# A change to a kernel

A Trainium2 kernel in Tile for eight cores. Each change is traced through the code before it is run; then its result is given, and at the end why.

## The inputs

From the reference program:

~~~python
D_MODEL = 1024
BATCH = 1
SEQ = 256
DEPTH = 2
N_MIXERS = 2
N_MEM = 256
HEAD_DIM = 64
MIX_WIDTH = D_MODEL
MEM_HEADS = 4
MEM_WIDTH = MEM_HEADS * HEAD_DIM
TOK_WIDTH = MIX_WIDTH - MEM_WIDTH
DIFF_HEADS = TOK_WIDTH // (2 * HEAD_DIM)
DIFF_V_DIM = 2 * HEAD_DIM
DIFF_WIDTH = DIFF_HEADS * DIFF_V_DIM
QK_A = DIFF_HEADS * 2 * HEAD_DIM
WIN_Q_HEADS = TOK_WIDTH // HEAD_DIM
WIN_GROUP = 3
WIN_KV_HEADS = WIN_Q_HEADS // WIN_GROUP
WIN_Q_WIDTH = WIN_Q_HEADS * HEAD_DIM
WIN_KV_WIDTH = WIN_KV_HEADS * HEAD_DIM
WIN_WIDTH = WIN_Q_WIDTH
WINDOW = 128
BLOCK = 128
D_FF = 2816
A_IN = 2 * QK_A + DIFF_WIDTH + MEM_WIDTH
B_IN = WIN_Q_WIDTH + 2 * WIN_KV_WIDTH + MEM_WIDTH
N_A = (DEPTH + 1) // 2
N_B = DEPTH // 2
DN_ALPHA = (2 * DEPTH) ** 0.25
DN_BETA = (8 * DEPTH) ** -0.25
LN_EPS = 1e-5
NEG = -1e30
kernel_name = 'hybrid_diffattn_swa_gqa_memory_macaron_deepnorm'
~~~

The reference program's inputs, by name, type and shape, before any split over the cores:

~~~text
x: bfloat16 [1, 256, 1024]
mem: bfloat16 [1, 256, 1024]
ffn1_w13: bfloat16 [2, 1024, 5632]
ffn1_w2: bfloat16 [2, 2816, 1024]
ln1_g: bfloat16 [2, 1024]
ln1_b: bfloat16 [2, 1024]
w_mem_kv: bfloat16 [2, 1024, 512]
w_out: bfloat16 [2, 1024, 1024]
ln2_g: bfloat16 [2, 1024]
ln2_b: bfloat16 [2, 1024]
ffn2_w13: bfloat16 [2, 1024, 5632]
ffn2_w2: bfloat16 [2, 2816, 1024]
ln3_g: bfloat16 [2, 1024]
ln3_b: bfloat16 [2, 1024]
a_w_in: bfloat16 [1, 1024, 2560]
a_lambda_q1: bfloat16 [1, 64]
a_lambda_k1: bfloat16 [1, 64]
a_lambda_q2: bfloat16 [1, 64]
a_lambda_k2: bfloat16 [1, 64]
a_subln_g: bfloat16 [1, 128]
b_w_in: bfloat16 [1, 1024, 1536]
b_sink: bfloat16 [1, 12]
~~~

## The kernel

This version passes the check below.

~~~python
import math
import numpy as np
import ml_dtypes
import concourse.bass as bass
from concourse import mybir
ALU = mybir.AluOpType
AF = mybir.ActivationFunctionType
BF = mybir.dt.bfloat16
F32 = mybir.dt.float32
FR = mybir.dt.float32r
HF = mybir.dt.float16
I32 = mybir.dt.int32
PE = mybir.EngineType.PE
D = 1024
FF = 2816
FS = FF // 8
ALPHA = 4.0 ** 0.25
EPS = 1e-5
EPS_LN = EPS / (ALPHA * ALPHA)
NEG = -1e30
G8 = [list(range(8))]
def input_shard_spec():
    ax = ("core_a", "core_b", "hbm")
    return {"ffn1_w2": (None, ax, None), "ffn2_w2": (None, ax, None), "w_out": (None, ax, None)}
def _slopes(n):
    return 2.0 ** (-8.0 * np.arange(1, n + 1) / n)
def _const_table():
    t = np.zeros((8, 128, 8), np.float32)
    sa, sb = _slopes(6), _slopes(12)
    for c in range(8):
        unit = c < 6
        t[c, :, 0] = 1.0 if unit else 0.0
        t[c, :, 1] = 0.0 if unit else 1.0
        t[c, :, 2] = -8.0 * sa[c] if unit else 0.0
        t[c, :, 3] = -8.0 * sb[2 * c] if unit else 0.0
        t[c, :, 4] = -8.0 * sb[2 * c + 1] if unit else 0.0
        t[c, :, 5] = NEG if unit else 0.0
        t[c, :, 6] = EPS if unit else 1.0
    return t
def kernel(tc, ins, outs):
    nc = tc.nc
    ve, sc, gp, sy = nc.vector, nc.scalar, nc.gpsimd, nc.sync
    last = {}
    class pe:
        @staticmethod
        def matmul(*a, **k):
            last["pe"] = nc.tensor.matmul(*a, **k)
        @staticmethod
        def transpose(*a, **k):
            last["pe"] = nc.tensor.transpose(*a, **k)
    pid = nc.partition_id()
    is_mem = (pid + 2) // 8
    ctab = nc.inline_tensor(_const_table(), name="core_table")
    ident_d = nc.inline_tensor(np.eye(128).astype(ml_dtypes.bfloat16), name="ident_tab")
    from contextlib import ExitStack
    sc.preload_act_table_set("exp_and_others")
    es = ExitStack()
    with es:
        wp = es.enter_context(tc.sbuf_pool(name="w", bufs=1))
        wk = es.enter_context(tc.sbuf_pool(name="wk", bufs=2))
        pp = es.enter_context(tc.psum_pool(name="pp", bufs=1))
        def T(shape, dt, name):
            return wp.tile(shape, dt, name=name)
        es.enter_context(tc.manual_schedule())
        def dep(ins_, key):
            tc.add_manual_dep(ins_.ins, last[key].ins.name, mybir.DependencyInfo(mybir.DependencyClass.Sync, mybir.DependencyReason.DATA), reason="pace")
        x_nat = wp.tile([128, 2, D], BF, name="x_nat", tag="nat", bufs=1)
        sy.dma_start(out=x_nat[:, 0, :], in_=ins["x"][0, 0:128, :])
        ident = T([128, 128], BF, "ident")
        sc.dma_start(out=ident[:], in_=ident_d[:, :])
        cst = T([128, 8], F32, "cst")
        rows = T([128, 128], BF, "rows")
        lamv = T([128, 4, 64], BF, "lamv")
        sinkt = T([128, 16], BF, "sinkt")
        w13 = {}
        w2 = {}
        def load_ffn(l, n, kp):
            src = ins[f"ffn{n}_w13"]
            t = wp.tile([128, 8, 768], BF, name=f"w13_{l}{n}", tag="w13", bufs=3)
            gp.memset(t[:, :, 352:384], 0.0)
            gp.memset(t[:, :, 736:768], 0.0)
            w13[l, n] = t
            u = wp.tile([128, 3, D], BF, name=f"w2_{l}{n}", tag="w2", bufs=3)
            w2[l, n] = u
            for k0 in range(0, 8, kp):
                for j in range(2):
                    s = src[l, 128 * k0:128 * (k0 + kp), bass.ds(pid * FS + j * FF, FS)]
                    yield sy.dma_start(out=t[:, k0:k0 + kp, 384 * j:384 * j + FS], in_=s.rearrange("(k p) f -> p k f", p=128))
            s = ins[f"ffn{n}_w2"]
            yield sy.dma_start(out=u[:, 0:2, :], in_=s[l, 0:256, :].rearrange("(k p) d -> p k d", p=128))
            yield sy.dma_start(out=u[0:96, 2, :], in_=s[l, 256:352, :])
        def cols(src2d, off, n, out):
            return sy.dma_start(out=out, in_=src2d[:, bass.ds(off, n)].rearrange("(k p) f -> p k f", p=128))
        for _ in load_ffn(0, 1, 2):
            pass
        sy.dma_start(out=x_nat[:, 1, :], in_=ins["x"][0, 128:256, :])
        gb_names = ["ln1_g", "ln2_g", "ln3_g", "ln1_b", "ln2_b", "ln3_b"]
        gp.memset(rows[:], 0.0)
        for i, nm in enumerate(gb_names):
            sy.dma_start(out=rows[16 * i:16 * i + 16, :], in_=ins[nm][:, :].rearrange("l (c p) -> (l c) p", p=128))
        sy.dma_start(out=rows[96:97, :], in_=ins["a_subln_g"][:, :])
        sy.dma_start(out=cst[:], in_=ctab[bass.ds(pid, 1), :, :].rearrange("o p f -> (o p) f"))
        wb, wob = {}, {}
        def load_mix(l):
            par = pid % 2
            src = ins["a_w_in" if l == 0 else "b_w_in"][0]
            q = wp.tile([128, 8, 128], BF, name=f"wq{l}", tag="wq", bufs=2)
            kv = [wp.tile([128, 8, 128], BF, name=f"w{c}{l}", tag=f"w{c}", bufs=2) for c in "kv"]
            wob[l] = wp.tile([128, D], BF, name=f"wob{l}", tag="wob", bufs=2)
            wb[l] = (q, *kv)
            offs = (pid * 128 + 768, pid * 128 + 1536) if l == 0 else ((pid // 3) * 128 + 768, (pid // 3) * 128 + 1024)
            with tc.If(pid < 6) as br:
                for t, o in zip(kv, offs):
                    cols(src, o, 128, t[:])
            with br.Else():
                for t, o in zip(kv, (par * 128, par * 128 + 256)):
                    cols(ins["w_mem_kv"][l], o, 128, t[:])
            yield None
            yield cols(src, pid * 128 + is_mem * (1536 if l == 0 else 512), 128, q[:])
            yield sy.dma_start(out=wob[l][:], in_=ins["w_out"][l, :, :])
        def conv_mix(l):
            a = [pid % 3 // 2, ((pid + pid // 6) % 3 + 1) // 2]
            q, *kv = wb[l]
            ts = [q]
            for t in kv:
                n = wp.tile([128, 8, 128], BF, name="wx", bufs=2)
                for s in range(2):
                    gp.tensor_copy(n[:, :, 64 * s:64 * s + 64], t[:, :, bass.ds(a[s] * 64, 64)])
                ts.append(n)
            wb[l] = ts
        mem_nat = T([128, 2, D], BF, "mem_nat")
        for h in range(2):
            sy.dma_start(out=mem_nat[:, h, :], in_=ins["mem"][0, 128 * h:128 * h + 128, :])
        for _ in load_mix(0):
            pass
        for i, nm in enumerate(["a_lambda_q1", "a_lambda_k1", "a_lambda_q2", "a_lambda_k2"]):
            sy.dma_start(out=lamv[:, i, :], in_=ins[nm][0:1, :].broadcast_to([128, 64]))
        gp.memset(sinkt[:], NEG)
        sy.dma_start(out=sinkt[:, 0:12], in_=ins["b_sink"][0:1, :].broadcast_to([128, 12]))
        def later():
            yield from load_ffn(0, 2, 4)
            yield from load_ffn(1, 1, 4)
            yield from load_mix(1)
            yield from load_ffn(1, 2, 4)
        later_it = later()
        def bulk(n):
            for _ in range(n):
                d = next(later_it, 0)
                if d not in (0, None) and "pe" in last:
                    dep(d, "pe")
        identh = T([128, 128], HF, "identh")
        onef = T([128, 128], F32, "onef")
        ones = T([128, 128], FR, "ones")
        ones128 = T([128, 128], FR, "ones128")
        dist = T([128, 2, 256], F32, "dist")
        biasA = T([128, 2, 256], F32, "biasA")
        biasB = [T([128, 2, 256], F32, f"biasB{s}") for s in range(2)]
        def consts1():
            gp.memset(onef[:], 1.0)
            gp.tensor_copy(identh[:], ident[:])
            ve.tensor_scalar(ones[:], onef[:], 1.0 / 1024.0, None, ALU.mult)
            ve.tensor_scalar(ones128[:], onef[:], 1.0 / 128.0, None, ALU.mult)
            gp.iota(dist[:], pattern=[[128, 2], [-1, 256]], base=0, channel_multiplier=1, allow_small_or_imprecise_dtypes=True)
            ve.scalar_tensor_tensor(dist[:], dist[:], -1.0, dist[:], ALU.mult, ALU.max)
            for l in range(2):
                for b in range(2):
                    gp.memset(vm[l, b][:], 0.0)
                    gp.tensor_copy(v01[l, b][:], vm[l, b][:])
        def consts2():
            ve.tensor_scalar(biasA[:], dist[:], cst[:, 2:3], None, ALU.mult)
        def consts3():
            maskw = wk.tile([128, 2, 256], F32, name="maskw", tag="Sb", bufs=2)
            ve.tensor_scalar(maskw[:], dist[:], 128.5, cst[:, 5:6], ALU.is_gt, ALU.mult)
            for s in range(2):
                ve.scalar_tensor_tensor(biasB[s][:], dist[:], cst[:, 3 + s:4 + s], maskw[:], ALU.mult, ALU.add)
        def PS(shape, dt, tag, bufs):
            return pp.tile(shape, dt, name=tag, tag=tag, bufs=bufs)
        xT0 = [T([128, 8, 128], BF, f"xT{h}") for h in range(2)]
        xor_cur = [T([128, 16, 8], BF, f"xo_i{h}") for h in range(2)]
        def x_T(h):
            ps = PS([128, 8, 128], BF, "y", 2)
            for k in range(8):
                pe.transpose(ps[:, k, :], x_nat[:, h, 128 * k:128 * k + 128], ident[:])
            (ve.tensor_copy if h == 0 else sc.copy)(xT0[h][:], ps[:])
            ve.tensor_copy(xor_cur[h][:].rearrange("p t m -> p m t"), xT0[h][:, :, bass.ds(pid * 16, 16)])
            yield
        gb = T([128, 97], F32, "gb")
        def prep_gb():
            gbps = PS([128, 97], BF, "m", 1)
            pe.transpose(gbps[:], rows[0:97, :], ident[0:97, 0:97])
            ve.tensor_copy(gb[:], gbps[:])
        def g_of(n, l):
            return gb[:, (n - 1) * 16 + l * 8:(n - 1) * 16 + l * 8 + 8]
        def b_of(n, l):
            return gb[:, 48 + (n - 1) * 16 + l * 8:48 + (n - 1) * 16 + l * 8 + 8]
        gA = T([128, 1], F32, "gA")
        nls = T([128, 1], F32, "nls")
        nsink = T([128, 2], F32, "nsink")
        psink = T([128, 2], F32, "psink")
        memT = T([128, 8, 256], BF, "memT")
        def prep_small():
            lam_init = 0.8 - 0.6 * math.exp(0.0)
            ve.tensor_scalar(gA[:], gb[:, 96:97], 1.0 - lam_init, None, ALU.mult)
            ve.tensor_scalar(gA[:], gA[:], cst[:, 0:1], cst[:, 1:2], ALU.mult, ALU.add)
            lp = T([128, 2, 64], F32, "lp")
            lsum = T([128, 2], F32, "lsum")
            lamt = T([128, 1], F32, "lamt")
            for i in range(2):
                ve.tensor_tensor(lp[:, i, :], lamv[:, 2 * i, :], lamv[:, 2 * i + 1, :], ALU.mult)
            ve.tensor_reduce(lsum[:], lp[:], mybir.AxisListType.X, ALU.add)
            lex = T([128, 2], F32, "lex")
            sc.activation(lex[:], lsum[:], AF.Exp)
            ve.tensor_tensor(lamt[:], lex[:, 1:2], lex[:, 0:1], ALU.subtract)
            ve.tensor_scalar(lamt[:], lamt[:], lam_init, None, ALU.subtract)
            ve.tensor_tensor(nls[:], lamt[:], cst[:, 0:1], ALU.mult)
            ve.tensor_copy(psink[:], sinkt[:, bass.ds(pid * 2, 2)])
            ve.tensor_scalar(nsink[:], psink[:], -1.0, None, ALU.mult)
        def prep_mem():
            for h in range(2):
                ps = PS([128, 8, 128], BF, "y", 2)
                for k in range(8):
                    pe.transpose(ps[:, k, :], mem_nat[:, h, 128 * k:128 * k + 128], ident[:])
                sc.copy(memT[:, :, 128 * h:128 * h + 128], ps[:])
                yield
        km, vm, v01 = {}, {}, {}
        for l in range(2):
            for b in range(2):
                vm[l, b] = T([128, 2, 128], F32, f"vm{l}{b}")
                v01[l, b] = T([128, 2, 128], FR, f"v01_{l}{b}")
        def mem_kv(l):
            ps = PS([128, 256], F32, "gu", 3)
            for k in range(8):
                pe.matmul(ps[:], wb[l][1][:, k, :], memT[:, k, :], start=k == 0, stop=k == 7)
            km[l] = T([128, 256], F32, f"km{l}")
            sc.activation(km[l][:], ps[:], AF.Copy, scale=cst[:, 1:2])
            for b in range(2):
                ps = PS([128, 128], F32, "gu", 3)
                for k in range(8):
                    pe.matmul(ps[:], memT[:, k, 128 * b:128 * b + 128], wb[l][2][:, k, :], start=k == 0, stop=k == 7)
                t = vm[l, b]
                ve.tensor_scalar(t[:, 0, 0:64], ps[:, 0:64], cst[:, 1:2], None, ALU.mult)
                ve.tensor_scalar(t[:, 1, 64:128], ps[:, 64:128], cst[:, 1:2], None, ALU.mult)
        NST = 6
        rz, xg = {}, {}
        for i in range(3):
            for h in range(2):
                rz[i, h] = rz[i + 3, h] = T([128, 8, 16, 8], BF, f"rz{i}{h}")
                xg[i, h] = xg[i + 3, h] = T([128, 8, 16, 8], HF, f"xg{i}{h}")
        ofin = [T([16, D], BF, f"ofin{h}") for h in range(2)]
        og = [T([128, D], BF, f"og{h}") for h in range(2)]
        shared = [t[:] for t in (*[rz[i, h] for i in range(3) for h in range(2)], *[xg[i, h] for i in range(3) for h in range(2)], *og)]
        cc = es.enter_context(tc.collective(replica_groups=G8, shared_outs=shared, sems=24))
        sem_next = iter(range(24))
        def a2a(dst, src):
            s = cc.sems[next(sem_next)]
            inc = cc.remote_dma_broadcast_einops(dst[:].rearrange("p r t m -> p r (t m)"), src[:].rearrange("p r t m -> p r (t m)"), remote_sem=s, rearrange="R p S f -> S p R f")
            cc.wait_inc(s, inc, acquire=[dst[:]])
        def ag(dst, src):
            s = cc.sems[next(sem_next)]
            inc = cc.remote_dma_broadcast_einops(dst[:].rearrange("p r t m -> p r (t m)"), src[:].rearrange("p t m -> p (t m)"), remote_sem=s, repeat="R p f -> S p R f")
            cc.wait_inc(s, inc, acquire=[dst[:]])
        def xmov(i):
            if i < 0:
                return lambda h, k: xT0[h][:, k, :]
            return lambda h, k: xg[i, h][:].rearrange("p r t m -> p (r t) m")[:, :, k]
        def evac_y(i, h, ps2, scale):
            stg = wk.tile([128, 8, 16, 8], BF, name="stg")
            for j in range(2):
                dst = stg[:].rearrange("p r t m -> p m (r t)")[:, 4 * j:4 * j + 4, :]
                if j == 1:
                    sc.activation(dst, ps2[j][:], AF.Copy, scale=scale)
                else:
                    ve.tensor_scalar(dst, ps2[j][:], scale, None, ALU.mult)
            a2a(rz[i, h], stg)
        def ffn(i, l, n, h, kouter=False):
            mov = xmov(i - 1)
            W, U = w13[l, n], w2[l, n]
            hT = wk.tile([128, 3, 128], BF, name="hT")
            gus = [PS([128, 2, 128], F32, "gu", 3) for f in range(3)]
            def elem(f):
                e = wk.tile([128, 128], F32, name="e", bufs=4)
                sc.activation(e[:], gus[f][:, 0, :], AF.Tanh, scale=0.5)
                ve.scalar_tensor_tensor(e[:], e[:], 1.0, gus[f][:, 0, :], ALU.add, ALU.mult)
                ve.tensor_tensor(hT[:, f, :], e[:], gus[f][:, 1, :], ALU.mult)
            if kouter:
                for k in range(8):
                    for f in range(3):
                        for j in range(2):
                            pe.matmul(gus[f][:, j, :], W[:, k, 384 * j + 128 * f:384 * j + 128 * f + 128], mov(h, k), start=k == 0 and j == 0, stop=k == 7 and j == 1)
                for f in range(3):
                    elem(f)
                    yield
            else:
                for f in range(3):
                    for j in range(2):
                        for k in range(8):
                            pe.matmul(gus[f][:, j, :], W[:, k, 384 * j + 128 * f:384 * j + 128 * f + 128], mov(h, k), start=k == 0, stop=k == 7)
                    elem(f)
                    yield
            ys = [PS([128, 4, 128], F32, "y", 2) for _ in range(2)]
            for f in range(3):
                r = 128 if f < 2 else 96
                for m in range(8):
                    pe.matmul(ys[m // 4][:, m % 4, :], U[0:r, f, 128 * m:128 * m + 128], hT[0:r, f, :], start=f == 0 and m % 4 == 0, stop=f == 2 and m % 4 == 3)
                if f == 1:
                    yield
            evac_y(i, h, ys, 0.25 / ALPHA)
            yield
        def ln(i, l, n, h):
            z = PS([128, 128], F32, "z", 2)
            for s in range(8):
                pe.matmul(z[:], ident[:], rz[i, h][:, s, :, :].rearrange("p t m -> p (t m)"), start=s == 0, stop=False)
            pe.matmul(z[:], ident[:], xor_cur[h][:].rearrange("p t m -> p (t m)"), start=False, stop=True)
            zz = wk.tile([128, 2, 16, 8], FR, name="zz")
            z3 = z[:].rearrange("p (t m) -> p t m", m=8)
            sc.activation(zz[:, 1], z3, AF.Square)
            sc.copy(zz[:, 0], z3)
            yield
            st = PS([128, 2, 16, 8], F32, "z", 2)
            pe.matmul(st[:].rearrange("p a t m -> p (a t m)"), ones[:], zz[:].rearrange("p a t m -> p (a t m)"), start=True, stop=True)
            mv = wk.tile([128, 2, 16], F32, name="mv")
            ve.tensor_reduce(mv[:], st[:], mybir.AxisListType.X, ALU.add)
            mean = mv[:, 0, :]
            rstd = wk.tile([128, 16], F32, name="rstd")
            y2 = wk.tile([128, 16], F32, name="y2")
            var = wk.tile([128, 16], F32, name="var")
            c = wk.tile([128, 16, 8], F32, name="cz")
            ve.tensor_tensor(y2[:], mean, mean, ALU.mult)
            ve.scalar_tensor_tensor(var[:], mv[:, 1, :], EPS_LN, y2[:], ALU.add, ALU.subtract)
            ve.tensor_scalar(rstd[:].bitcast(I32), var[:].bitcast(I32), -0.5, float(0x5F3759DF), ALU.mult, ALU.add)
            ve.tensor_tensor(c[:], z3, mean.unsqueeze(2).broadcast_to([128, 16, 8]), ALU.subtract)
            ve.tensor_tensor(y2[:], rstd[:], rstd[:], ALU.mult)
            ve.scalar_tensor_tensor(y2[:], y2[:], -0.5, var[:], ALU.mult, ALU.mult)
            ve.scalar_tensor_tensor(rstd[:], y2[:], 1.5, rstd[:], ALU.add, ALU.mult)
            ve.tensor_tensor(c[:], c[:], g_of(n, l).unsqueeze(1).broadcast_to([128, 16, 8]), ALU.mult)
            ve.tensor_tensor(y2[:], rstd[:], rstd[:], ALU.mult)
            ve.tensor_tensor(c[:], c[:], rstd[:].unsqueeze(2).broadcast_to([128, 16, 8]), ALU.mult)
            ve.scalar_tensor_tensor(y2[:], y2[:], -0.5, var[:], ALU.mult, ALU.mult)
            ve.scalar_tensor_tensor(c[:], y2[:].unsqueeze(2).broadcast_to([128, 16, 8]), 1.5, c[:], ALU.add, ALU.mult)
            bb = b_of(n, l).unsqueeze(1).broadcast_to([128, 16, 8])
            xb = T([128, 16, 8], HF, f"xb{i}{h}")
            ve.tensor_tensor(xb[:], c[:], bb, ALU.add)
            if i < NST - 1:
                ag(xg[i, h], xb)
            xor_cur[h] = xb
            yield
        qT = {l: T([128, 256], FR, f"qT{l}") for l in range(2)}
        kT = {l: T([128, 256], FR, f"kT{l}") for l in range(2)}
        def proj(i, l, h):
            mov = xmov(i - 1)
            hs = slice(128 * h, 128 * h + 128)
            for j, dst in ((1, kT[l]), (0, qT[l])):
                ps = PS([128, 128], F32, "gu", 3)
                for k in range(8):
                    pe.matmul(ps[:], wb[l][j][:, k, :], mov(h, k), start=k == 0, stop=k == 7)
                if j == 0:
                    sc.copy(dst[:, hs], ps[:])
                else:
                    ve.scalar_tensor_tensor(dst[:, hs], ps[:], cst[:, 0:1], km[l][:, hs], ALU.mult, ALU.add)
                yield
            ps = PS([128, 128], F32, "gu", 3)
            for k in range(8):
                pe.matmul(ps[:], mov(h, k), wb[l][2][:, k, :], start=k == 0, stop=k == 7)
            v = v01[l, h]
            if l == 0:
                ve.scalar_tensor_tensor(v[:, 0, :], ps[:], cst[:, 0:1], vm[l, h][:, 0, :], ALU.mult, ALU.add)
                ve.scalar_tensor_tensor(v[:, 1, :], ps[:], nls[:, 0:1], vm[l, h][:, 1, :], ALU.mult, ALU.add)
            else:
                for s in range(2):
                    cs = slice(64 * s, 64 * s + 64)
                    ve.scalar_tensor_tensor(v[:, s, cs], ps[:, cs], cst[:, 0:1], vm[l, h][:, s, cs], ALU.mult, ALU.add)
            yield
        def attn(i, l, h):
            hs = slice(128 * h, 128 * h + 128)
            nm = wk.tile([128, 2], F32, name="nm")
            sm = wk.tile([128, 2], F32, name="sm")
            P = wk.tile([128, 2, 256], HF, name="P")
            Sb = wk.tile([128, 2, 256], F32, name="Sb", tag="Sb", bufs=2)
            for s in range(2):
                ss = slice(64 * s, 64 * s + 64)
                S = PS([128, 256], F32, "gu", 3)
                pe.matmul(S[:], qT[l][ss, hs], kT[l][ss, :], start=True, stop=True)
                bias = biasA[:, h, :] if l == 0 else biasB[s][:, h, :]
                init = 3e38 if l == 0 else nsink[:, s:s + 1]
                ve.tensor_tensor_reduce(Sb[:, s, :], S[:], bias, -0.125, init, ALU.add, ALU.min, nm[:, s:s + 1])
                sc.activation(P[:, s, :], Sb[:, s, :], AF.Exp, bias=nm[:, s:s + 1], scale=-1.0, accum_out=sm[:, s:s + 1])
            if l == 1:
                sk = wk.tile([128, 2], F32, name="sk")
                for s in range(2):
                    sc.activation(sk[:, s:s + 1], psink[:, s:s + 1], AF.Exp, bias=nm[:, s:s + 1])
                ve.tensor_tensor(sm[:], sm[:], sk[:], ALU.add)
            rc = wk.tile([128, 2], F32, name="rc")
            ve.reciprocal(rc[:], sm[:])
            dg = wk.tile([128, 2, 128], HF, name="dg")
            for s in range(2):
                ve.tensor_scalar(dg[:, s, :], ident[:], rc[:, s:s + 1], None, ALU.mult)
            yield
            PTs = wk.tile([128, 2, 2, 128], FR, name="PTs")
            for s in range(2):
                PT = PS([128, 2, 128], F32, "gu", 3)
                for kb in range(2):
                    pe.matmul(PT[:, kb, :], P[:, s, 128 * kb:128 * kb + 128], dg[:, s, :], start=True, stop=True)
                (ve.tensor_copy if s == 0 else sc.copy)(PTs[:, s], PT[:])
            yield
            oT = PS([128, 128], F32, "z", 2)
            for s in range(2):
                for kb in range(2):
                    pe.matmul(oT[:], v01[l, kb][:, s, :], PTs[:, s, kb, :], start=s + kb == 0, stop=s + kb == 2)
            of = wk.tile([128, 128], HF, name="of")
            if l == 0:
                sq = wk.tile([128, 128], FR, name="sq")
                sc.activation(sq[:], oT[:], AF.Square)
                ms = PS([128, 128], F32, "m", 1)
                pe.matmul(ms[:], ones128[:], sq[:], start=True, stop=True)
                rr = wk.tile([128, 128], F32, name="rr")
                sc.activation(rr[:], ms[:], AF.Ln, scale=cst[:, 0:1], bias=cst[:, 6:7])
                sc.activation(rr[:], rr[:], AF.Exp, scale=-0.5)
                ve.scalar_tensor_tensor(of[:], oT[:], gA[:, 0:1], rr[:], ALU.mult, ALU.mult)
            else:
                ve.tensor_copy(of[:], oT[:])
            yield
            ys = [PS([128, 4, 128], F32, "y", 2) for _ in range(2)]
            for m in range(8):
                pe.matmul(ys[m // 4][:, m % 4, :], wob[l][:, 128 * m:128 * m + 128], of[:], start=True, stop=True)
            evac_y(i, h, ys, 1.0 / ALPHA)
            yield
        def final(h):
            ps = PS([16, 8, 128], HF, "y", 2)
            for m in range(8):
                pe.transpose(ps[:, m, :], xor_cur[h][:, :, m], identh[:])
            (ve.tensor_copy if h == 0 else sc.copy)(ofin[h][:].rearrange("p (m d) -> p m d", d=128), ps[:])
            s = cc.sems[next(sem_next)]
            inc = cc.remote_dma_broadcast_einops(og[h][:], ofin[h][:], remote_sem=s, repeat="R p f -> S (R p) f")
            cc.wait_inc(s, inc, acquire=[og[h][:]])
            sy.dma_start(out=outs[0][0, 128 * h:128 * h + 128, :], in_=og[h][:])
        def go(g, n=99, b=0):
            for _ in range(n):
                if next(g, 0) == 0:
                    break
            bulk(b)
        go(x_T(0))
        fa = ffn(0, 0, 1, 0, kouter=True)
        go(fa, 3)
        go(x_T(1))
        consts1()
        go(fa)
        fb = ffn(0, 0, 1, 1)
        prep_gb()
        consts2()
        for l in range(2):
            i = 3 * l
            la = ln(i, l, 1, 0)
            lb = ln(i, l, 1, 1)
            go(fb, 3)
            if l == 0:
                pm = prep_mem()
                go(pm, 1)
                go(la, 1, 1)
                go(fb, 1)
                go(la, 1, 1)
                go(fb, 1)
                go(pm, 1)
                mem_kv(l)
                prep_small()
            else:
                go(la, 1)
                go(fb, 1)
                go(la, 1)
                go(fb, 1)
                consts3()
                mem_kv(l)
            go(lb, 1, 2)
            pa, pb = proj(i + 1, l, 0), proj(i + 1, l, 1)
            go(pa, 1, 1)
            go(lb, 1)
            go(pa, 2, 1)
            if l == 0:
                sc.preload_act_table_set("natural_log_exp_and_others")
            aa, ab = attn(i + 1, l, 0), attn(i + 1, l, 1)
            go(pb, 1, 1)
            go(aa, 1)
            go(pb, 1, 1)
            go(ab, 1)
            go(pb, 1)
            go(aa, 1, 1)
            go(ab, 1, 1)
            go(aa, 1)
            go(ab, 1, 1)
            go(aa, 1)
            go(ab, 1, 1)
            if l == 0:
                sc.preload_act_table_set("exp_and_others")
            la, lb = ln(i + 1, l, 2, 0), ln(i + 1, l, 2, 1)
            fa, fb = ffn(i + 2, l, 2, 0), ffn(i + 2, l, 2, 1)
            go(la, 1)
            go(la, 1, 1)
            go(lb, 1)
            go(lb, 1)
            go(fa, 3, 2)
            go(fa, 2, 1)
            la = ln(i + 2, l, 3, 0)
            go(fb, 3, 2)
            go(la, 1)
            go(fb, 1, 1)
            go(la, 1)
            if l == 0:
                conv_mix(1)
            go(fb, 1)
            lb = ln(i + 2, l, 3, 1)
            if l == 0:
                fa, fb = ffn(i + 3, 1, 1, 0), ffn(i + 3, 1, 1, 1)
                go(fa, 1)
                go(lb, 1)
                go(fa, 1)
                go(lb, 1)
                go(fa)
            else:
                final(0)
                go(lb)
                final(1)
~~~

## The check

Each version is built for the chip and then run in the instruction-level simulator with its race detector on. The run must end, and the outputs must be finite and agree with the reference within bounds. A version can fail by a data race, a semaphore race, a deadlock, NaN or inf, wrong values, a read of memory that it has not written, or a refusal by the build. The simulator fills memory that was never written with NaN and refuses most reads of bytes that still belong to an earlier tile. Tile gives a tile its slot at its first write; tiles of one tag take their slots in the order in which the code first writes them, while other ready work may be reordered; a deadlock over slots is found when the kernel is built. The race detector takes semaphore waits and drains, with what follows from them, as order. Queue order serves between TensorE's matmuls and transposes, except in the row-tile case below; on another engine it does not order a compute instruction's write after an earlier compute instruction's read, whatever the distance. It also counts as data races, when nothing orders them, two engines on one PSUM bank and 32-partition quadrant, reads included; two matmuls from different row tiles of one tiling mode into one bank and quadrant; and two Pool instructions in which different Q7 cores both read or both write the same 16 partitions, the cores being counted from each operand's start partition. A wait on an engine's compute instruction covers its earlier compute instructions. Most reads of SBUF or PSUM bytes last written under another tensor's name are refused, padding included.

## Change 1, to the kernel above

~~~diff
--- before.py
+++ after.py
@@ -18,6 +18,7 @@
 EPS = 1e-5
 EPS_LN = EPS / (ALPHA * ALPHA)
 NEG = -1e30
+RS = (1.87661680, -1.25213725, 0.375520646)
 G8 = [list(range(8))]
 def input_shard_spec():
     ax = ("core_a", "core_b", "hbm")
@@ -91,9 +92,12 @@
             yield sy.dma_start(out=u[0:96, 2, :], in_=s[l, 256:352, :])
         def cols(src2d, off, n, out):
             return sy.dma_start(out=out, in_=src2d[:, bass.ds(off, n)].rearrange("(k p) f -> p k f", p=128))
-        for _ in load_ffn(0, 1, 2):
+        ffn0_loads = load_ffn(0, 1, 2)
+        for _ in range(8):
+            next(ffn0_loads)
+        sy.dma_start(out=x_nat[:, 1, :], in_=ins["x"][0, 128:256, :])
+        for _ in ffn0_loads:
             pass
-        sy.dma_start(out=x_nat[:, 1, :], in_=ins["x"][0, 128:256, :])
         gb_names = ["ln1_g", "ln2_g", "ln3_g", "ln1_b", "ln2_b", "ln3_b"]
         gp.memset(rows[:], 0.0)
         for i, nm in enumerate(gb_names):
@@ -109,6 +113,7 @@
             wob[l] = wp.tile([128, D], BF, name=f"wob{l}", tag="wob", bufs=2)
             wb[l] = (q, *kv)
             offs = (pid * 128 + 768, pid * 128 + 1536) if l == 0 else ((pid // 3) * 128 + 768, (pid // 3) * 128 + 1024)
+            yield cols(src, pid * 128 + is_mem * (1536 if l == 0 else 512), 128, q[:])
             with tc.If(pid < 6) as br:
                 for t, o in zip(kv, offs):
                     cols(src, o, 128, t[:])
@@ -116,7 +121,6 @@
                 for t, o in zip(kv, (par * 128, par * 128 + 256)):
                     cols(ins["w_mem_kv"][l], o, 128, t[:])
             yield None
-            yield cols(src, pid * 128 + is_mem * (1536 if l == 0 else 512), 128, q[:])
             yield sy.dma_start(out=wob[l][:], in_=ins["w_out"][l, :, :])
         def conv_mix(l):
             a = [pid % 3 // 2, ((pid + pid // 6) % 3 + 1) // 2]
@@ -131,13 +135,12 @@
         mem_nat = T([128, 2, D], BF, "mem_nat")
         for h in range(2):
             sy.dma_start(out=mem_nat[:, h, :], in_=ins["mem"][0, 128 * h:128 * h + 128, :])
-        for _ in load_mix(0):
-            pass
         for i, nm in enumerate(["a_lambda_q1", "a_lambda_k1", "a_lambda_q2", "a_lambda_k2"]):
             sy.dma_start(out=lamv[:, i, :], in_=ins[nm][0:1, :].broadcast_to([128, 64]))
         gp.memset(sinkt[:], NEG)
         sy.dma_start(out=sinkt[:, 0:12], in_=ins["b_sink"][0:1, :].broadcast_to([128, 12]))
         def later():
+            yield from load_mix(0)
             yield from load_ffn(0, 2, 4)
             yield from load_ffn(1, 1, 4)
             yield from load_mix(1)
@@ -177,6 +180,12 @@
             return pp.tile(shape, dt, name=tag, tag=tag, bufs=bufs)
         xT0 = [T([128, 8, 128], BF, f"xT{h}") for h in range(2)]
         xor_cur = [T([128, 16, 8], BF, f"xo_i{h}") for h in range(2)]
+        wz = T([128, 512], BF, "wz")
+        ve.memset(wz[:], 0.0)
+        def fill(n):
+            ps = PS([128, 512], F32, "m", 1)
+            for _ in range(n):
+                nc.tensor.matmul(ps[:], wz[:, 0:128], wz[:], start=True, stop=True)
         def x_T(h):
             ps = PS([128, 8, 128], BF, "y", 2)
             for k in range(8):
@@ -325,18 +334,19 @@
             y2 = wk.tile([128, 16], F32, name="y2")
             var = wk.tile([128, 16], F32, name="var")
             c = wk.tile([128, 16, 8], F32, name="cz")
+            p2 = wk.tile([128, 16], F32, name="p2")
+            bc = lambda t: t.unsqueeze(2).broadcast_to([128, 16, 8])
             ve.tensor_tensor(y2[:], mean, mean, ALU.mult)
+            ve.tensor_tensor(c[:], z3, bc(mean), ALU.subtract)
             ve.scalar_tensor_tensor(var[:], mv[:, 1, :], EPS_LN, y2[:], ALU.add, ALU.subtract)
+            ve.tensor_tensor(c[:], c[:], g_of(n, l).unsqueeze(1).broadcast_to([128, 16, 8]), ALU.mult)
             ve.tensor_scalar(rstd[:].bitcast(I32), var[:].bitcast(I32), -0.5, float(0x5F3759DF), ALU.mult, ALU.add)
-            ve.tensor_tensor(c[:], z3, mean.unsqueeze(2).broadcast_to([128, 16, 8]), ALU.subtract)
             ve.tensor_tensor(y2[:], rstd[:], rstd[:], ALU.mult)
-            ve.scalar_tensor_tensor(y2[:], y2[:], -0.5, var[:], ALU.mult, ALU.mult)
-            ve.scalar_tensor_tensor(rstd[:], y2[:], 1.5, rstd[:], ALU.add, ALU.mult)
-            ve.tensor_tensor(c[:], c[:], g_of(n, l).unsqueeze(1).broadcast_to([128, 16, 8]), ALU.mult)
-            ve.tensor_tensor(y2[:], rstd[:], rstd[:], ALU.mult)
-            ve.tensor_tensor(c[:], c[:], rstd[:].unsqueeze(2).broadcast_to([128, 16, 8]), ALU.mult)
-            ve.scalar_tensor_tensor(y2[:], y2[:], -0.5, var[:], ALU.mult, ALU.mult)
-            ve.scalar_tensor_tensor(c[:], y2[:].unsqueeze(2).broadcast_to([128, 16, 8]), 1.5, c[:], ALU.add, ALU.mult)
+            ve.tensor_tensor(c[:], c[:], bc(rstd[:]), ALU.mult)
+            ve.tensor_tensor(y2[:], y2[:], var[:], ALU.mult)
+            ve.tensor_scalar(p2[:], y2[:], RS[2], RS[1], ALU.mult, ALU.add)
+            ve.tensor_tensor(p2[:], p2[:], y2[:], ALU.mult)
+            ve.scalar_tensor_tensor(c[:], bc(p2[:]), RS[0], c[:], ALU.add, ALU.mult)
             bb = b_of(n, l).unsqueeze(1).broadcast_to([128, 16, 8])
             xb = T([128, 16, 8], HF, f"xb{i}{h}")
             ve.tensor_tensor(xb[:], c[:], bb, ALU.add)
@@ -438,31 +448,33 @@
                 if next(g, 0) == 0:
                     break
             bulk(b)
+        fill(7)
         go(x_T(0))
-        fa = ffn(0, 0, 1, 0, kouter=True)
+        fa, fb = ffn(0, 0, 1, 0, kouter=True), ffn(0, 0, 1, 1)
         go(fa, 3)
         go(x_T(1))
         consts1()
+        go(fb, 2)
         go(fa)
-        fb = ffn(0, 0, 1, 1)
         prep_gb()
-        consts2()
+        bulk(1)
         for l in range(2):
             i = 3 * l
             la = ln(i, l, 1, 0)
             lb = ln(i, l, 1, 1)
-            go(fb, 3)
             if l == 0:
                 pm = prep_mem()
+                go(fb, 2)
+                go(pm, 1)
+                go(fb, 1)
+                go(la, 1, 2)
                 go(pm, 1)
                 go(la, 1, 1)
-                go(fb, 1)
-                go(la, 1, 1)
-                go(fb, 1)
-                go(pm, 1)
+                consts2()
                 mem_kv(l)
                 prep_small()
             else:
+                go(fb, 3)
                 go(la, 1)
                 go(fb, 1)
                 go(la, 1)
@@ -477,17 +489,23 @@
             if l == 0:
                 sc.preload_act_table_set("natural_log_exp_and_others")
             aa, ab = attn(i + 1, l, 0), attn(i + 1, l, 1)
+            fill(4)
             go(pb, 1, 1)
             go(aa, 1)
             go(pb, 1, 1)
             go(ab, 1)
             go(pb, 1)
+            fill(4)
             go(aa, 1, 1)
+            fill(2)
             go(ab, 1, 1)
             go(aa, 1)
+            fill(2)
             go(ab, 1, 1)
+            fill(2)
             go(aa, 1)
             go(ab, 1, 1)
+            fill(6)
             if l == 0:
                 sc.preload_act_table_set("exp_and_others")
             la, lb = ln(i + 1, l, 2, 0), ln(i + 1, l, 2, 1)
~~~

### Trace

1. Hunks in order.
- `RS`: three constants for the layer-norm polynomial.
- `ffn0_loads`: eight `next` calls, then the `x_nat[:, 1, :]` load, then the rest.
- `load_mix`: the `q` load moves before the `If`.
- `load_mix(0)` moves into `later()`, drained by `bulk`.
- `wz` [128,512] BF and `fill(n)`: a PSUM tile in tag `m` (bufs 1).
- `ln`: new `p2`; one cubic-order step replaces two Newton steps.
- Startup: `fill(7)`, `go(fb, 2)` before `go(fa)`, `bulk(1)`, `consts2` later.
- Loop, l=0: `go(fb, 2)`, `go(pm, 1)`, `go(fb, 1)`, then `la`; tag `y` (bufs 2) is touched.
- `fill` calls around attention, tag `m`.

2. Does the split of `ffn0_loads` lose a load? With kp=2, k0 is 0, 2, 4, 6 and j is 0, 1: eight yields, then two for `w2`. Eight `next` calls take the w13 loads; the `for` takes the two others. `x_nat[:, 1, :]` is written before `x_T(1)`. Nothing lost.

3. Is every deferred load issued before its reader? `later()` now yields mix0 = items 1-3 (`q`, the `If` with its `yield None`, `wob`), ffn(0,2) = 4-9, ffn(1,1) = 10-15, mix1 = 16-18, ffn(1,2) = 19-24. `bulk(1)` gives 1; `go(la, 1, 2)` reaches 3; `go(la, 1, 1)` reaches 4. `mem_kv(0)` follows, and `wb[0][1]`, `wb[0][2]` were written at item 2. `go(lb,1,2)` gives 6, the two `pa` calls 8, `pb` 10, `aa`/`ab` 14, `go(la,1,1)` 15. `ffn(2, 0, 2, ...)` starts there and needs item 9. `go(fa,3,2)` 17, `go(fa,2,1)` 18, `go(fb,3,2)` 20, `go(fb,1,1)` 21. `conv_mix(1)` needs item 18. In l=1 items 22-24 come in `go(lb,1,2)` and the first `pa`. All are in time.

4. `wz` and `fill`. `ve.memset(wz[:], 0.0)` is the write under that name before `fill(7)`. The output [128,512] F32 is 2048 bytes, exactly one bank, and N=512 is within the limit the Trainium skill gives for one matmul. Banks: y 2, gu 3, m 1, z 2, total 8, unchanged. Is the next `m` user safe? `gbps` is written by TensorE after TensorE. A `fill` after `ms` must wait for the `AF.Ln` read of `ms`; that activation depends on `pe.matmul(ms[:], ...)`, which is earlier on the queue. No cycle. `fill` does not set `last["pe"]`, which still holds an earlier instruction.

5. SBUF: growth is 1024 bytes for `wz` plus two small `p2` slots. A rough sum of the tiles is near 176 KiB per partition against about 208 KiB usable, so space does not decide.

6. `ln` arithmetic. With y the bit-trick seed and t = var·y², the code forms `p2 = RS[2]*t + RS[1]`, times t, plus `RS[0]`, and multiplies `c`, which already holds (z-mean)·g·y. At t = 1: 1.87661680 - 1.25213725 + 0.375520646 = 1.00000. The series is 1.875 - 1.25t + 0.375t², so this is the third-order step tuned over the seed's few-percent error; the residual is about 1e-4 or less, below fp16/bf16 scale. `y2` is rewritten by `rstd*rstd` after its reader `var`; `rstd` reads `var`, so the wait for it covers that reader. `p2` is written before it is read. `z3` is the only PSUM operand of its instruction. Closed.

7. Startup slots. `fa` (kouter) runs three steps, taking all three `gu` slots, each read by its `elem`. `go(fb, 2)` then takes two `gu` slots again after `elem(0)` and `elem(1)` of `fa`, already issued. `hT` has two slots, one per half; `e` has four and its uses are consumed in order. `go(fa)` takes both `y` slots after `x_T(0)` and `x_T(1)` were copied out, and evacuates them. Consistent.

8. Where does `fb` stand at the loop? Its yields without kouter: f=0 (1), f=1 (2), f=2 (3), then `if f == 1: yield` inside the `ys` loop (4), then after `evac_y` (5). The startup `go(fb, 2)` consumes 1 and 2. In l=0 `go(fb, 2)` consumes 3 and 4.

Step 4 runs f=0 and f=1 for m = 0..7, writing `ys[m // 4]`: m 0-3 into `ys[0]`, m 4-7 into `ys[1]`. Both tag-`y` slots are now held by `fb`, and neither has been read.

9. Next line: `go(pm, 1)`. It runs `ps = PS([128, 8, 128], BF, "y", 2)` and eight transposes into it. This is a third live tile in a tag of two. Its first write needs `ys[0]` or `ys[1]` of `fb` released. The readers of both are in `evac_y(i, h, ys, 0.25 / ALPHA)`, which need the f=2 matmuls (`stop=f == 2`). Those are traced only in the following `go(fb, 1)`, behind the transposes on the TensorE stream.

Could the f=2 matmuls go ahead of the stalled transposes? The body is under `tc.manual_schedule()`, whose name and the hand interleaving indicate written order. In that order the transposes wait for a release that waits for matmuls behind them: a cycle.

10. Was this pattern present before? The old order was `go(fb, 3)`, `go(pm, 1)`, ..., `go(fb, 1)`, ..., `go(fb, 1)`, `go(pm, 1)`: `pm` ran before yield 4 and after yield 5, never between. No other place in the printed loop opens a `y` tile between steps 4 and 5 of an `ffn`; the l=1 branch does not either, having no `pm`.

11. Remaining: `consts2` writes `biasA` before `attn`, and `cst` and `dist` are ready. `prep_small` reads `gb` after `prep_gb`. Both close.

12. Weighing: loads, arithmetic, `fill` and space hold. The one fault is the third `y` tile opened while both slots hold half-accumulated `ys`. It is met on every core and does not depend on data. The only escape is a scheduler that moves the f=2 matmuls ahead despite the manual schedule. The forecast is a slot deadlock, most likely found while the kernel is built.

Verdict before the run: it deadlocks (chance of passing: 14 in 100).

### Result

The version deadlocked.

~~~text
concourse.bass_interp.DeadlockException: Deadlock detected!
Tile y_434 (needed by I-435, InstMatmult from kernel.py::51) is waiting for a slot of tag 'y' (without tag= or offset=, a tile's tag is its name) of pool 'pp' (bufs=2); all of that tag's slots are held by y_416, y_417.
If the tiles on a line above must be live at the same time, raise bufs= for their tag or give some of them another tag.
Core 0, ins I-436, InstMatmult from kernel.py::51 deadlocked waiting for instruction I-435, InstMatmult from kernel.py::51 to start in instruction I-436
Core 0, ins I-437, InstMatmult from kernel.py::51 deadlocked waiting for instruction I-436, InstMatmult from kernel.py::51 to start in instruction I-437
~~~

## Trying a fix

Steps 8 to 10 found this fault. `y_416` and `y_417` are the `ys` pair of `fb`; `y_434` is the third `y` tile, in `prep_mem`. I-435, the first of its transposes, comes from kernel.py::51, the body of `transpose`; I-436 and I-437 queue behind it.

~~~diff
--- before.py
+++ after.py
@@ -465,7 +465,7 @@
             if l == 0:
                 pm = prep_mem()
+                go(fb, 1)
+                go(pm, 1)
                 go(fb, 2)
-                go(pm, 1)
-                go(fb, 1)
                 go(la, 1, 2)
                 go(pm, 1)
~~~

`pm` now takes its `y` slot after step 3 of `fb`, when the tiles of `fa` are already read by `evac_y`; its own `sc.copy` frees it, so steps 4 and 5 can open and finish `ys`. The second `pm` step follows the evacuation. Step totals, `bulk` counts and space are unchanged. What remains is a fault the build deadlock hid, in `fill`, the deferred loads or `ln`; their recount closes. Chance of passing: 88 in 100.

The patched version passed the check.

The run confirms the repair: with `pm` advanced between yields 3 and 4 of `fb`, no `y` slot is missing at its first write, and no second fault shows; the patched version was not run on a chip. The patch cures the fault for the check. It gives up one interleaving: the first `pm` transposes no longer stand between the f=1 and f=2 matmuls of `fb`.

## Why change 1 failed

The rule comes from the check and the message: a tag has `bufs` slots, and a tile needs one at its first write. Under `tc.manual_schedule()`, a slot whose release needs matmuls traced later on the same engine cannot be waited for there. In the first kernel the same `"y"` line was safe: `pm` ran after yields 3 and 5 of `fb`, never between 4 and 5.

On a chip. The build stops while the instructions are being ordered, so no program exists and nothing reaches a chip.

The trace in hindsight. The forecast was right, and by the real cause. Steps 8 and 9 decided it.

Step 3 has one slip: "`conv_mix(1)` needs item 18". It copies only the two `kv` tiles of `wb[1]`, which the `If` loads write (item 17), and passes `q` (item 16) on unread; item 18 is `wob`. Its conclusion stands, since 21 items have been issued by then.

Step 9 rested partly on a guess, that the name of `tc.manual_schedule()` and the hand interleaving "indicate written order". The result settles that doubt and the escape named in step 12: the f=2 matmuls did not pass the stalled transposes. The patched version passes with the lines of steps 3 to 7 and 11 as they were, which agrees with the conclusions there but tests none of them alone.

To carry over. When generator steps that share a tag are reordered, recount which yield each generator stands at, and check that no new tile of the tag is first written while every slot holds a tile whose release needs instructions that come after that write on the same engine, directly or through another engine.
